# A change to a kernel

A Trainium2 kernel in Tile. Each change is traced through the code before it is run; then its result is given, and at the end why.

## The inputs

From the reference program:

~~~python
D_MODEL = 1024
BATCH = 1
SEQ = 1024
DEPTH = 2
CHUNK = 64
PAST_CHUNKS = 8
BAND = (PAST_CHUNKS + 1) * CHUNK
PAD = PAST_CHUNKS * CHUNK
N_LAYERS_A = DEPTH // 2
N_LAYERS_B = DEPTH - N_LAYERS_A
HEAD_DIM = 64
A_HEADS = D_MODEL // HEAD_DIM
A_WIDTH = A_HEADS * HEAD_DIM
MAX_REL = 128
B_HEADS = D_MODEL // (2 * HEAD_DIM)
B_WIDTH = B_HEADS * 2 * HEAD_DIM
ROT_DIM = HEAD_DIM // 4
ROPE_THETA = 500000.0
Q_BLOCK = 128
RMS_EPS = 1e-6
NEG_INF = -1e30
kernel_name = "yoco_chunked_relpos_diff_attention_trunk"
_drawn_inputs = setup_inputs
def setup_inputs(seed: int = 0) -> dict:
    key = jax.random.key(seed)
    ks = jax.random.split(key, 20)
    f32 = jnp.float32
    nrm = lambda k, shp, s: jax.random.normal(k, shp, f32) * s
    x = jax.random.normal(ks[0], (BATCH, SEQ, D_MODEL), f32)
    offset = jax.random.randint(ks[1], (BATCH, 1), 0, 64, dtype=jnp.int32) * CHUNK
    positions = (offset + jnp.arange(SEQ, dtype=jnp.int32)[None, :]).astype(jnp.int32)
    return {
        "x": x,
        "positions": positions,
        "a_norm_pre": 1.0 + nrm(ks[2], (N_LAYERS_A, D_MODEL), 0.01),
        "a_w_in": nrm(ks[3], (N_LAYERS_A, D_MODEL, 4 * A_WIDTH), D_MODEL ** -0.5),
        "a_rel_bias": nrm(ks[4], (N_LAYERS_A, A_HEADS, 2 * MAX_REL + 1), 0.5),
        "a_w_out": nrm(ks[5], (N_LAYERS_A, A_WIDTH, D_MODEL), A_WIDTH ** -0.5),
        "a_norm_post": 1.0 + nrm(ks[6], (N_LAYERS_A, D_MODEL), 0.01),
        "kv_norm": 1.0 + nrm(ks[7], (D_MODEL,), 0.01),
        "kv_w": nrm(ks[8], (D_MODEL, 2 * B_WIDTH), D_MODEL ** -0.5),
        "b_norm_pre": 1.0 + nrm(ks[9], (N_LAYERS_B, D_MODEL), 0.01),
        "b_w_in": nrm(ks[10], (N_LAYERS_B, D_MODEL, 2 * B_WIDTH), D_MODEL ** -0.5),
        "b_lambda_q1": nrm(ks[11], (N_LAYERS_B, HEAD_DIM), 0.1),
        "b_lambda_k1": nrm(ks[12], (N_LAYERS_B, HEAD_DIM), 0.1),
        "b_lambda_q2": nrm(ks[13], (N_LAYERS_B, HEAD_DIM), 0.1),
        "b_lambda_k2": nrm(ks[14], (N_LAYERS_B, HEAD_DIM), 0.1),
        "b_subln": 1.0 + nrm(ks[15], (N_LAYERS_B, 2 * HEAD_DIM), 0.01),
        "b_w_out": nrm(ks[16], (N_LAYERS_B, B_WIDTH, D_MODEL), B_WIDTH ** -0.5),
        "b_norm_post": 1.0 + nrm(ks[17], (N_LAYERS_B, D_MODEL), 0.01),
    }
def setup_inputs(seed=0):
    import zlib
    import numpy as np
    out = dict(_drawn_inputs(seed))
    spreads = {}
    factors = {'a_norm_pre': 3.009,
     'a_norm_post': 5.557,
     'kv_norm': 7.52,
     'b_norm_pre': 7.511,
     'b_subln': 8.0,
     'b_norm_post': 8.0}
    for name, (base, spread) in spreads.items():
        noise = np.random.default_rng([zlib.crc32(name.encode()), seed]).standard_normal(out[name].shape)
        drawn = base * np.exp(spread * noise) if base else spread * noise
        out[name] = __import__('jax').numpy.asarray(drawn.astype(out[name].dtype))
    for name, factor in factors.items():
        out[name] = (out[name] * factor).astype(out[name].dtype)
    return out
~~~

## The kernel

This version passes the check below. Parts that the changes do not touch are left out, as marked.

~~~python
import heapq
import math
from collections import defaultdict
from contextlib import ExitStack
import concourse.bass as bass
import concourse.tile as tile
from concourse import mybir
from concourse.masks import make_identity
from concourse._compat import with_exitstack
F32 = mybir.dt.float32
F32R = mybir.dt.float32r
BF16 = mybir.dt.bfloat16
# ... lines 13 to 18 left out
S = 1024
D = 1024
P = 128
NT = S // P
NC = D // P
AH = 16
NREL = 257
EPS = 1e-6
NEG = -1.0e30
# ... lines 28 to 42 left out
def bcast_rows(ap, n):
    return ap.broadcast_to([P, n])
class Ticks:
    def __init__(self):
        self.pos = self.seq = 0
# ... lines 48 to 50 left out
    def at(self, t, fn):
        self.pre[max(t, self.pos)].append(fn)
    def after(self, t, fn, rank=1):
        self._put(max(t, self.pos), fn, rank)
    def later(self, k, fn, rank=1):
        self._put(self.pos + k, fn, rank)
# ... lines 57 to 59 left out
    def tick(self, n):
        todo = self.pre[self.pos]
# ... lines 62 to 64 left out
        if self.filler is not None:
            for _ in range(n):
                if next(self.filler, self) is self:
                    self.filler = None
                    break
            more = self.filler is not None
        todo = self.post[self.pos]
        while todo:
            heapq.heappop(todo)[2]()
        self.pos += 1
        return more
    def run(self, n, per):
        for _ in range(n):
            self.tick(per)
    def drain(self, per):
        while self.tick(per):
            pass
# ... lines 82 to 96 stand in the diff
    w_out_b = b_w_out[0].rearrange("(c p) n -> p c n", p=P)
    rel = a_rel_rev[0]
    cp = ctx.enter_context(tc.tile_pool(name="const", bufs=1))
    mp = ctx.enter_context(tc.tile_pool(name="main", bufs=2))
    dp = ctx.enter_context(tc.tile_pool(name="scratch", bufs=1, space=DRAM))
    psS = ctx.enter_context(tc.tile_pool(name="psS", bufs=1, space=PSUM))
    psP = ctx.enter_context(tc.tile_pool(name="psP", bufs=2, space=PSUM))
    psT = ctx.enter_context(tc.tile_pool(name="psT", bufs=3, space=PSUM))
    psV = ctx.enter_context(tc.tile_pool(name="psV", bufs=1, space=PSUM))
    bias_t = dp.tile([AH, NT + 1, P, 640], F32, name="bias_t")
    rev = dp.tile([AH, 383], F32, name="rev")
    skew = [dp.tile([P * 383], F32, name=f"skew{h}") for h in range(AH)]
    otA = [dp.tile([D, 256], F32, name=f"otA{p}") for p in range(4)]
    otB = [dp.tile([D, 256], F32, name=f"otB{p}") for p in range(4)]
# ... lines 111 to 116 stand in the diff
    halfpi = cp.tile([P, 1], F32, name="halfpi")
    def st():
        return mp.tile([P, 1], F32, tag="st", name="st", bufs=20)
    def acc_tile():
        return psP.tile([P, 512], F32, tag="pp", name="acc")
    def tp_tile():
        return psT.tile([P, 512], F32, tag="tp", name="tp")
    def av_tile():
        return psV.tile([P, 512], F32, tag="av", name="av")
    def transpose(dst, src):
        T.transpose(dst, src, ident)
# ... lines 128 to 131 left out
    def rstd_of(sums, n):
        r = st()
        if len(sums) == 2:
            G.tensor_scalar(out=r, in0=sums[0], scalar1=sums[1], scalar2=1.0 / n, op0=ALU.add, op1=ALU.mult)
            G.tensor_scalar(out=r, in0=r, scalar1=1.0, scalar2=EPS, op0=ALU.mult, op1=ALU.add)
        else:
            G.tensor_scalar(out=r, in0=sums[0], scalar1=1.0 / n, scalar2=EPS, op0=ALU.mult, op1=ALU.add)
        G.tensor_tensor(out=r, in0=r, in1=mhalf, op=ALU.pow)
        return r
    def sumsq(src, dump):
        ss = st()
        A.activation(dump, src, AF.Square, accum_out=ss)
        return ss
    def hi_of(src, hi):
        A.copy(out=hi, in_=src)
    def lo_of(src, hi, lo):
        V.tensor_tensor(out=lo, in0=src, in1=hi.bitcast(F32), op=ALU.subtract)
    def w_tile(name):
        return mp.tile([P, NC, P], F32R, tag="w", name=name, bufs=6)
    def w_split(w):
        hi, lo = w_tile("whi"), w_tile("wlo")
        for k in range(2):
            c = slice(k * 4, k * 4 + 4)
            K.later(k, lambda c=c: hi_of(w[:, c, :], hi[:, c, :]), 2)
            K.later(k + 1, lambda c=c: lo_of(w[:, c, :], hi[:, c, :], lo[:, c, :]), 2)
        return hi, lo
    class Weights:
        def __init__(self, specs):
            self.specs, self.raw, self.cut = specs, {}, {}
        def load(self, k, queue=adma):
            if k < len(self.specs) and k not in self.raw:
                view, n = self.specs[k]
                self.raw[k] = w_tile("wst").bitcast(F32)
                queue(out=self.raw[k], in_=view[n])
        def ready(self, k):
            return k in self.cut
        def split(self, k):
            self.load(k + 1)
            self.cut[k] = w_split(self.raw[k])
    class Prepared:
        def __init__(self, specs):
            self.specs, self.cut, self.begun = specs, {}, set()
        def prepare(self, k):
            view, n, gain = self.specs[k]
            w = mp.tile([P, D], F32, tag="h", name="w", bufs=4)
            w3 = w.rearrange("p (c n) -> p c n", n=P)
            adma(out=w3, in_=view[n])
            def cut():
                hi = mp.tile([P, D], F32, tag="h", name="wh", bufs=4)
                for j in range(2):
                    c = slice(j * 512, j * 512 + 512)
                    K.later(j, lambda c=c: hi_of(w[:, c], hi[:, c].bitcast(F32R)), 2)
                    K.later(j + 1, lambda c=c: lo_of(w[:, c], hi[:, c].bitcast(F32R), w[:, c].bitcast(F32R)), 2)
                K.later(4, lambda: [dma(out=wcut[k][:, 0, :], in_=hi), dma(out=wcut[k][:, 1, :], in_=w)])
            def scaled(half):
                c = slice(half * 4, half * 4 + 4)
                G.tensor_tensor(out=w3[:, c, :], in0=w3[:, c, :],
                                in1=gain[:, c].unsqueeze(2).broadcast_to([P, 4, P]), op=ALU.mult)
            for half in range(2):
                K.later(6 + half, lambda half=half: scaled(half), 2)
            K.later(8, cut)
        def load(self, k, queue=adma):
            if k < len(self.specs) and k not in self.cut:
                self.cut[k] = w_tile("whi"), w_tile("wlo")
                for l in range(2):
                    queue(out=self.cut[k][l].bitcast(F32), in_=wcut[k][:, l, :].rearrange("p (c n) -> p c n", n=P))
        def ready(self, k):
            return k in self.begun
        def split(self, k):
            self.begun.add(k)
            self.load(k + 1)
    def mm_group(w, xT):
        hi, lo = w
        acc = acc_tile()
        for c in range(NC):
            T.matmul(acc, lhsT=hi[:, c, :], rhs=xT(0, c), start=(c == 0), stop=False)
            yield acc
            T.matmul(acc, lhsT=hi[:, c, :], rhs=xT(1, c), start=False, stop=False)
            yield acc
# ... lines 211 to 222 stand in the diff
                m += 1
                if m == 2 and n + 1 < len(seq):
                    k = 4 * seq[n + 1][0] + seq[n + 1][1]
                    if not W.ready(k):
                        W.split(k)
                if m == 24:
                    done(u, kind, half, acc)
# ... lines 230 to 285 stand in the diff
    pl = cp.tile([P, 8], I32, name="pl")
    p0h = cp.tile([P, 2], I32, name="p0h")
    dh = cp.tile([P, 8], F32, name="dh")
    dl = cp.tile([P, 8], F32, name="dl")
    p0f = cp.tile([P, 2], F32, name="p0f")
    fr = cp.tile([P, 8], F32, name="fr")
    dev = cp.tile([P, 1], F32, name="dev")
    V.tensor_scalar(out=ph, in0=pcol, scalar1=16, scalar2=None, op0=ALU.arith_shift_right)
    V.tensor_scalar(out=pl, in0=pcol, scalar1=65535, scalar2=None, op0=ALU.bitwise_and)
    V.tensor_scalar(out=p0h[:, 0:1], in0=p0, scalar1=16, scalar2=None, op0=ALU.arith_shift_right)
    V.tensor_scalar(out=p0h[:, 1:2], in0=p0, scalar1=65535, scalar2=None, op0=ALU.bitwise_and)
    V.tensor_copy(out=p0f, in_=p0h)
    V.tensor_copy(out=fr, in_=frame)
    V.tensor_copy(out=dh, in_=ph)
    V.tensor_copy(out=dl, in_=pl)
    V.tensor_scalar(out=dh, in0=dh, scalar1=p0f[:, 0:1], scalar2=65536.0, op0=ALU.subtract, op1=ALU.mult)
    V.scalar_tensor_tensor(out=dl, in0=dl, scalar=p0f[:, 1:2], in1=fr, op0=ALU.subtract, op1=ALU.subtract)
    V.tensor_tensor(out=dl, in0=dl, in1=dh, op=ALU.add)
    V.tensor_tensor(out=dl, in0=dl, in1=dl, op=ALU.mult)
    V.tensor_reduce(out=dev, in_=dl, axis=AX.X, op=ALU.max)
    fps = tp_tile()
    transpose(fps[0:1, 0:P], dev)
    flf = cp.tile([1, 1], F32, name="flf")
    fli = cp.tile([1, 1], I32, name="fli")
    V.tensor_reduce(out=flf, in_=fps[0:1, 0:P], axis=AX.X, op=ALU.max)
    V.tensor_scalar(out=flf, in0=flf, scalar1=1.0, scalar2=None, op0=ALU.min)
    V.tensor_copy(out=fli, in_=flf)
# ... lines 313 to 328 stand in the diff
    sub = cp.tile([P, 1], F32, name="sub")
    kvg = cp.tile([P, NC], F32, name="kvg")
    bng = cp.tile([P, NC], F32, name="bng")
    fq = cp.tile([P, 1], F32, name="fq")
    cells = {}
    def small_loads():
        lt = lp.tile([P, 512], F32, tag="g", name="lt", bufs=2)
        cells["lv"] = lv = lt[:, 0:256].rearrange("p (k n) -> p k n", n=64)
        cells["lprod"] = lt[:, 256:384].rearrange("p (k n) -> p k n", n=64)
        for k, a in enumerate((lq1, lk1, lq2, lk2)):
            dma(out=lv[:, k, :], in_=a.broadcast_to([P, 64]))
        dma(out=sub, in_=b_subln.rearrange("o p -> p o"))
        dma(out=kvg, in_=kv_norm.rearrange("(c p) -> p c", p=P))
        dma(out=bng, in_=b_norm_pre[0].rearrange("(c p) -> p c", p=P))
        dma(out=fq, in_=rope_freq)
    def small_work():
        lv, lprod = cells["lv"], cells["lprod"]
        V.tensor_tensor(out=lprod, in0=lv[:, 0::2, :], in1=lv[:, 1::2, :], op=ALU.mult)
        V.tensor_reduce(out=lsum, in_=lprod, axis=AX.X, op=ALU.add)
        A.activation(lsum, lsum, AF.Exp)
        V.tensor_scalar(out=nlam, in0=lsum[:, 1:2], scalar1=lsum[:, 0:1], scalar2=-LAM_INIT,
                        op0=ALU.subtract, op1=ALU.add)
        V.tensor_scalar(out=sub, in0=sub, scalar1=0.5 * (1.0 - LAM_INIT), scalar2=None, op0=ALU.mult)
    def bias_skew(h):
        dma(out=skew[h].rearrange("(o p x) -> o p x", o=1, x=383),
            in_=rev[h:h + 1].unsqueeze(1).broadcast_to([1, P, 383]))
    def bias_build(h, k):
        def part1():
            b = mp.tile([P, D], F32, tag="h", name="b", bufs=4)
            dma(out=b[:, 384:640], in_=skew[h][127:127 + P * 382].rearrange("(p x) -> p x", x=382)[:, 0:256])
            K.later(4 if h < 2 else 7, lambda: part2(b))
        def part2(b):
            V.tensor_copy(out=b[:, 0:384], in_=b[:, 384:385].broadcast_to([P, 384]))
            V.memset(b[64:128, 0:64], NEG)
            V.memset(b[0:64, 576:640], NEG)
            dma(out=bias_t[h, NT], in_=b[:, 0:640])
        K.later(k, lambda: bias_skew(h))
        K.later(k + 4, part1)
    def uT_dst(R, t):
        half, k = t // 4, (t % 4) * P
        return lambda hl, cg: R[:, half * 8 + cg * 4:half * 8 + cg * 4 + 4, hl * 512 + k:hl * 512 + k + P]
    def uT(R):
        return lambda half: lambda hl, c: R[:, half * 8 + c, hl * 512:(hl + 1) * 512]
    def transposed(u, cg, dst, spare=False):
        pt = acc_tile() if spare else tp_tile()
        for k in range(4):
            c = cg * 4 + k
            transpose(pt[:, k * P:(k + 1) * P], u[:, c * P:(c + 1) * P])
# ... lines 377 to 391 stand in the diff
        def ks(par):
            return R[:, par * 8 + 2:par * 8 + 4, :]
        def vv(par, half):
            return R[:, par * 8 + 4 + half, :].rearrange("p (b n) -> p b n", b=4)
        def pt(ring):
            ptc[0] += 1
            return R[:, ring[ptc[0] % len(ring)], :].rearrange("p (l n) -> p l n", l=2)
        return qq, ks, vv, pt
    qqA, ksA, vvA, ptA = slots_of(R2)
    qqB, ksB, vvB, ptB = slots_of(R1)
    ptc = [0]
    def halves(m):
        return slice(64 * m, 64 * m + 64), slice(64 - 64 * m, 128 - 64 * m)
    def split_q(src, qq, half, k):
        def lo():
            for m in range(2):
                r, o = halves(m)
                q = qq(half, m)
                lo_of(src[r, :], q[r, 0, :], q[r, 1, :])
                dma(out=q[o].bitcast(F32), in_=q[r].bitcast(F32))
        def hi():
            for m in range(2):
                r, o = halves(m)
                hi_of(src[r, :], qq(half, m)[r, 0, :])
        K.later(k, hi)
        K.later(k + 1, lo)
    def split_k(src, kt, k):
        def hi():
            for m in range(2):
                r, o = halves(m)
                hi_of(src[r, :], kt[r, m, :])
        def lo():
            for m in range(2):
                r, o = halves(m)
# ... lines 426 to 434 stand in the diff
                transpose(pt[:, b * P:(b + 1) * P], vt[:, b * P:(b + 1) * P])
            pv = view(pt)
# ... lines 437 to 448 stand in the diff
    gA = defaultdict(list)
# ... lines 450 to 465 stand in the diff
        w = (i + 1 - j0) * P
        c0 = P if w == 5 * P else 0
        for a, b in ((c0, min(512, c0 + w)), (512, c0 + w)):
            for l in range(2):
                if a < b:
                    T.matmul(sp[:, a:b], lhsT=q[:, l, (i % 4) * P:(i % 4 + 1) * P],
# ... lines 472 to 474 left out
    def scores(sp, add, w):
        s = lp.tile([P, 1024], F32, tag="s", name="s", bufs=4)
        mx = st()
        V.tensor_tensor_reduce(out=s[:, 0:w], in0=sp, in1=add, op0=ALU.add,
                               op1=ALU.min, scale=-0.125, scalar=BIG, accum_out=mx)
        return s, mx
    def expo(s, mx, w):
        sums = st()
        A.activation(s[:, 0:w], s[:, 0:w], AF.Exp, bias=mx, scale=-1.0, accum_out=sums)
        return sums
    def attA(u, base):
        par = u % 2
        for sidx in range(8):
            pr, hh = sidx // 2, sidx % 2
            attA_pair(u, par, pr, hh, base + 6 * sidx)
    avs = {}
    def attA_pair(u, par, pr, hh, t0):
        i0, i1 = 2 * pr, 2 * pr + 1
        sm = {}
        def head(i, t):
# ... lines 495 to 497 left out
            def load():
                bt = lp.tile([P, 1024], F32, tag="bb", name="bt", bufs=3)
                dma(out=bt[:, 640 - w:640],
                    in_=bias_t[2 * u + hh, bass.ds(flag * (i - NT) + NT, 1)]
                    .rearrange("o p c -> (o p) c")[:, 640 - w:640])
                cell["b"] = bt
            def mm():
                cell["sp"] = qk(qqA, ksA(par), hh, i, j0)
# ... lines 506 to 532 left out
        def batch(b, grp, t):
            def tr():
                tp = tp_tile()
                col = 0
                for j, iis in grp:
                    for i in iis:
                        s, j0 = sm[i]
                        transpose(tp[:, col:col + P], s[:, (j - j0) * P:(j - j0 + 1) * P])
                        col += P
                pt = ptA((14, 15, 6, 7) if u < 7 else (15, 14))
                K.later(0, lambda: hi_of(tp[:, 0:col], pt[:, 0, 0:col]))
                K.later(1, lambda: lo_of(tp[:, 0:col], pt[:, 0, 0:col], pt[:, 1, 0:col]), 0)
                K.at(K.pos + (4 if u < 7 else 3), lambda: av(pt))
            def av(pt):
# ... lines 547 to 550 left out
                for n_, (j, iis) in enumerate(grp):
# ... lines 552 to 554 left out
                    last = b == len(groups) - 1 and n_ == len(grp) - 1
# ... lines 556 to 581 left out
    def wout(view, R, n, k):
        def chunks(c):
            cs = slice(n * 512, (n + 1) * 512)
            w = mp.tile([P, 2, 512], F32, tag="h", name="w", bufs=4)
            adma(out=w, in_=view[:, c:c + 2, cs])
            hi = R[:, n * 8 + c:n * 8 + c + 2, 0:512]
            lo = R[:, n * 8 + c:n * 8 + c + 2, 512:1024]
# ... lines 589 to 593 left out
    class OutTiles:
        def __init__(self, src):
            self.src, self.raw, self.cut = src, {}, {}
        def load(self, t):
            if t < NT:
                src = self.src[t // 2]
                assert stored[src.name] == 8
                o = w_tile("oT").bitcast(F32)
                dma(out=o, in_=src.rearrange("(c p) n -> p c n", p=P)[:, :, (t % 2) * P:(t % 2 + 1) * P])
                self.raw[t] = o
        def split(self, t):
            o = self.raw[t]
            hi, lo = w_tile("ohi"), w_tile("olo")
            G.tensor_scalar(out=hi, in0=o, scalar1=1.0, scalar2=1.0, op0=ALU.mult, op1=ALU.mult)
            K.later(1, lambda: lo_of(o, hi, lo), 2)
            self.cut[t] = (hi, lo)
    OUT = [(0, 0), (1, 0), (0, 1), (1, 1)] + [(t, n) for t in range(2, NT) for n in range(2)]
    def out_stream(O, R, gpost, res, dst, more):
        ys, fin = {}, {}
        for gi, (t, n) in enumerate(OUT):
            hi, lo = O.cut[t]
# ... lines 615 to 637 left out
        yg = lp.tile([P, 512], F32, tag="px", name="yg", bufs=3)
        dump = lp.tile([P, 512], F32, tag="px", name="dump", bufs=3)
        ss = sumsq(y, dump)
        V.tensor_tensor(out=yg, in0=y, in1=g, op=ALU.mult)
        return yg, ss
    def finish(t, first, second, h, dst, more):
        def a():
            r = rstd_of([first[1], second[1]], D)
            def b(n):
                cs = slice(n * 512, (n + 1) * 512)
                V.scalar_tensor_tensor(out=h[:, cs], in0=(first, second)[n][0], scalar=r, in1=h[:, cs],
                                       op0=ALU.mult, op1=ALU.add)
                dma(out=dst[:, cs], in_=h[:, cs])
# ... lines 651 to 654 left out
    def trig_tables(step):
# ... lines 656 to 679 left out
        todo.append(ts(n, ang, -1.0, None, ALU.mult))
        todo.append(lambda: V.tensor_tensor(out=n, in0=n, in1=ang, op=ALU.min))
        todo.append(lambda: A.activation(n, n, AF.Sin, bias=halfpi, scale=1.0))
        todo.append(lambda: A.activation(ang, ang, AF.Sin))
        todo.append(lambda: put(0, n))
        todo.append(lambda: put(1, ang))
        todo.append(ts(na, ang, -1.0, None, ALU.mult))
# ... lines 687 to 690 left out
    def layer_b_tiles():
        for k, nm in enumerate(("cos", "sin")):
            rot[nm] = lp.tile([P, S], F32, tag="bb", name=nm, bufs=3)
            G.memset(rot[nm], 1.0 - k)
            for m in (0, 8, 64, 72):
                dma(out=rot[nm][m:m + 8, :], in_=trig[0 if k == 0 else 1 + (m % 64 == 0)])
        rot["mask"] = mask = lp.tile([P, S], BF16, tag="mask", name="mask", bufs=1)
        G.memset(mask, 0.0)
        G.memset(mask[0:64, S - 64:S], NEG)
        for k in range(2):
            rot[k] = lp.tile([P, 512], F32, tag=f"sw{k}", name=f"sw{k}", bufs=1)
            G.memset(rot[k], 0.0)
    swc = [0]
    def rope(acc, half, then):
        cs = slice(half * 512, (half + 1) * 512)
        xs = lp.tile([P, 512], F32, tag="px", name="xs", bufs=3)
        w = rot[swc[0] % 2]
        swc[0] += 1
        def a():
            A.copy(out=xs, in_=acc)
            for m in (0, 64):
                dma(out=w[m:m + 8, :], in_=xs[m + 8:m + 16, :])
                dma(out=w[m + 8:m + 16, :], in_=xs[m:m + 8, :])
        K.later(0, a)
        K.later(2, lambda: G.tensor_tensor(out=xs, in0=xs, in1=rot["cos"][:, cs], op=ALU.mult))
        K.later(3, lambda: G.tensor_tensor(out=w, in0=w, in1=rot["sin"][:, cs], op=ALU.mult))
        K.later(6, lambda: V.tensor_tensor(out=xs, in0=xs, in1=w, op=ALU.add))
        then(xs, 6 + 1)
    def doneB(u, kind, half, acc):
        par = u % 2
        if kind == 0:
# ... lines 722 to 728 stand in the diff
            gate(acc, gB[u])
# ... lines 730 to 736 stand in the diff
        def part(m, t):
            def mm():
                cell["sp"] = qk(qqB, ksB(par), m, i, 0)
            def red():
                cell[m] = scores(cell["sp"], rot["mask"][:, S - w:S], w)
            def ex():
                cell[m, "sum"] = expo(*cell[m], w)
            K.at(t, mm)
            K.after(t, red, 0)
            K.after(t + 1, ex, 1)
        def norm():
            cell["r0"] = inverse(cell[0, "sum"])
        def mix():
# ... lines 750 to 753 left out
            V.tensor_scalar(out=cell["nc"], in0=cell[0, "sum"], scalar1=r1, scalar2=nlam,
                            op0=ALU.mult, op1=ALU.mult)
            V.scalar_tensor_tensor(out=s0[:, 0:w], in0=s1[:, 0:w], scalar=cell["nc"], in1=s0[:, 0:w],
                                   op0=ALU.mult, op1=ALU.add)
        part(0, t0)
        part(1, t0 + 3)
        K.after(t0 + 5, norm)
        K.after(t0 + 6, mix, 1)
        nbat = (i + 4) // 4
        def batch(b, t):
            j0 = 4 * b
            nb = min(4, i + 1 - j0)
            def tr():
                tp = tp_tile()
                s0 = cell[0][0]
                for k in range(nb):
                    transpose(tp[:, k * P:(k + 1) * P], s0[:, (j0 + k) * P:(j0 + k + 1) * P])
                pt = ptB((14, 15, 6, 7))
                K.later(0, lambda: hi_of(tp[:, 0:nb * P], pt[:, 0, 0:nb * P]))
                K.later(1, lambda: lo_of(tp[:, 0:nb * P], pt[:, 0, 0:nb * P], pt[:, 1, 0:nb * P]), 0)
                K.at(K.pos + 4, lambda: av(pt))
            def av(pt):
# ... lines 776 to 779 left out
                for k in range(nb):
                    for l in range(2):
                        n = 256 - l * P
                        T.matmul(acc[:, 0:n], lhsT=pt[:, l, k * P:(k + 1) * P], rhs=vvB(par, b)[:, k, 0:n],
# ... lines 784 to 787 left out
        def close(acc):
            tt = lp.tile([P, 256], F32, tag="o", name="tt", bufs=3)
            r0 = cell["r0"]
            def c2():
                V.scalar_tensor_tensor(out=tt[:, 0:P], in0=acc[:, 0:P], scalar=r0, in1=tt[:, 0:P],
                                       op0=ALU.mult, op1=ALU.add)
            def c3():
                cell["r"] = rstd_of([sumsq(tt[:, 0:P], tt[:, P:256])], P)
            def c4():
                V.tensor_scalar(out=tt[:, P:256], in0=tt[:, 0:P], scalar1=cell["r"], scalar2=None, op0=ALU.mult)
            def c5():
                if i % 2 == 0:
                    avs["o"] = tp_tile()
# ... lines 801 to 803 left out
            def c6():
                pr = i // 2
                ot = lp.tile([P, 256], F32, tag="o", name="ot", bufs=3)
                V.scalar_tensor_tensor(out=ot, in0=avs["o"][:, 0:256], scalar=sub,
                                       in1=gB[u][pr // 2][:, (pr % 2) * 256:(pr % 2 + 1) * 256],
                                       op0=ALU.mult, op1=ALU.mult)
                store(otB[pr], u, ot)
            K.later(0, lambda: A.activation(tt[:, 0:P], acc[:, P:256], AF.Copy, scale=r0), 0)
# ... lines 812 to 814 left out
            K.at(K.pos + 7, c5)
# ... lines 816 to 818 left out
    def load_gpost(src):
        g = mp.tile([P, D], F32, tag="gbc", name="gbc", bufs=1)
        dma(out=g, in_=src.broadcast_to([P, D]))
        gpost[0] = g
    def next_norm(t, h):
        z = mp.tile([P, D], F32, tag="h", name="z", bufs=4)
        r = rstd_of([sumsq(h, z)], D)
        K.later(1, lambda: A.activation(z, h, AF.Copy, scale=r))
        for cg in range(2):
            K.at(K.pos + (6 + cg if t == NT - 1 else 8 + 2 * cg), lambda cg=cg: transposed(z, cg, uT_dst(R2, t)))
    WB = Prepared([(w, off + u, gn) for u in range(8)
                   for w, off, gn in ((w_kv, 0, kvg), (w_in_b, 0, bng), (w_kv, NC, kvg), (w_in_b, NC, bng))])
    OA, OB = OutTiles(otA), OutTiles(otB)
    def tile_of(ap):
        return lambda t: ap[t * P:(t + 1) * P, :]
    FILL = 4
    out_a = START + 390
    start_b = out_a + 96
    out_b = start_b + 393
    def program():
        yield from proj_stream(WA, uT(R1), doneA, 3, True)
# ... lines 840 to 853 stand in the diff
        attA(u, START + 48 * u + 24)
        attB(u, start_b + 48 * u + 24)
    K.after(START + 14, small_loads)
    K.after(START + 28, small_work)
    K.after(START + 60, lambda: trig_tables(2))
    K.after(START + 40, lambda: load_gpost(a_norm_post))
    K.after(start_b + 40, lambda: load_gpost(b_norm_post))
    for k in range(32):
        K.after(START + 30 + 21 * k // 2, lambda k=k: WB.prepare(k))
    K.after(start_b - 14, lambda: WB.load(0))
    K.after(start_b - 40, layer_b_tiles)
    K.after(start_b - 11, lambda: WB.split(0))
    for O, w, R, t0, lead in ((OA, w_out_a, R1, out_a, 6), (OB, w_out_b, R2, out_b, 7)):
        wout(w, R, 0, t0 - 19)
        wout(w, R, 1, t0 - 2)
# ... lines 869 to 875 stand in the diff
def general_bias(nc, tc, gp, positions, rel, bias_t):
    V = nc.vector
    dma = nc.scalar.dma_start
    kk = gp.tile([P, S], I32, name="kk")
    k2 = gp.tile([P, S], I32, name="k2")
    kh = gp.tile([P, 512 + S], F32, name="kh")
    kl = gp.tile([P, 512 + S], F32, name="kl")
    qi = gp.tile([P, 24], I32, name="qi")
    ph = gp.tile([P, NT], F32, name="ph")
    pl = gp.tile([P, NT], F32, name="pl")
# ... lines 886 to 892 stand in the diff
    dma(out=qi[:, 0:8], in_=positions.rearrange("o (i p) -> p (o i)", p=P))
    for k in (kh, kl):
        V.memset(k[:, 0:512], 0.0)
    V.tensor_scalar(out=k2, in0=kk, scalar1=16, scalar2=None, op0=ALU.arith_shift_right)
    V.tensor_copy(out=kh[:, 512:512 + S], in_=k2)
    V.tensor_scalar(out=k2, in0=kk, scalar1=65535, scalar2=None, op0=ALU.bitwise_and)
    V.tensor_copy(out=kl[:, 512:512 + S], in_=k2)
    V.tensor_scalar(out=qi[:, 8:16], in0=qi[:, 0:8], scalar1=16, scalar2=None, op0=ALU.arith_shift_right)
    V.tensor_scalar(out=qi[:, 16:24], in0=qi[:, 0:8], scalar1=65535, scalar2=None, op0=ALU.bitwise_and)
    V.tensor_copy(out=ph, in_=qi[:, 8:16])
    V.tensor_copy(out=pl, in_=qi[:, 16:24])
    with tc.For_i(0, NT, 1) as i:
        V.tensor_scalar(out=idx, in0=kh[:, bass.ds(i * P, 640)], scalar1=ph[:, bass.ds(i, 1)], scalar2=65536.0,
                        op0=ALU.subtract, op1=ALU.mult)
        V.scalar_tensor_tensor(out=idx, in0=kl[:, bass.ds(i * P, 640)], scalar=pl[:, bass.ds(i, 1)], in1=idx,
# ... lines 908 to 924 stand in the diff
def _rope_constants():
    import numpy as np
    inv = np.power(np.float32(500000.0), -np.arange(8, dtype=np.float32) * np.float32(2.0) / np.float32(16)).astype(np.float32)
    return np.repeat(inv, 16).reshape(P, 1)
def kernel(**inputs):
    import numpy as np
    import concourse.bacc as bacc
    from concourse.bass_utils import run_bass_kernel_spmd
    nc = bacc.Bacc("TRN2", target_bir_lowering=False, num_devices=1, dynamic_dma_scratch_size=1024)
    arrays, args = {}, []
    def add(name, a):
        a = np.ascontiguousarray(a)
        arrays[f"in_{name}_dram"] = a
        args.append(nc.dram_tensor(f"in_{name}_dram", a.shape, mybir.dt.from_np(a.dtype), kind="ExternalInput").ap())
    for name in _INS:
# ... lines 940 to 949 stand in the diff
    r = run_bass_kernel_spmd(nc, [arrays], core_ids=[0])
    return r.results[0]["out_0_dram"]
~~~

## The check

Each version is built for the chip and then run in the instruction-level simulator with its race detector on. The run must end, and the outputs must be finite and agree with the reference within bounds. A version can fail by a data race, a semaphore race, a deadlock, NaN or inf, wrong values, a read of memory that it has not written, or a refusal by the build. The simulator fills memory that was never written with NaN and refuses most reads of bytes that still belong to an earlier tile. Tile gives a tile its slot at its first write; tiles of one tag take their slots in the order in which the code first writes them, while other ready work may be reordered; a deadlock over slots is found when the kernel is built.

## Change 1, to the kernel above

~~~diff
--- before.py
+++ after.py
@@ -82,15 +82,16 @@
 @with_exitstack
 def trunk(ctx, tc, x, positions, a_norm_pre, a_w_in, a_rel_rev, a_w_out, a_norm_post,
           kv_norm, kv_w, b_norm_pre, b_w_in, lq1, lk1, lq2, lk2, b_subln, b_w_out,
-          b_norm_post, rope_freq, out):
+          b_norm_post, rope_freq, x_t, out):
     nc = tc.nc
     V, A, G, T = nc.vector, nc.scalar, nc.gpsimd, nc.tensor
     dma = nc.sync.dma_start
     adma = nc.scalar.dma_start
     K = Ticks()
     START = 5
-    AV = 4
+    RS = (START + 12, START + 23)
     x2 = x[0]
+    xT = x_t.rearrange("(c p) n -> p c n", p=P)
     o2 = out[0]
     w_in_a, w_kv, w_in_b = a_w_in, kv_w, b_w_in
     w_out_a = a_w_out[0].rearrange("(c p) n -> p c n", p=P)
@@ -111,6 +112,7 @@
     hsc = [dp.tile([P, D], F32, name=f"hsc{t}") for t in range(NT)]
     trig = dp.tile([3, 8, S], F32, name="trig")
     wcut = [dp.tile([P, 2, D], F32, name=f"wcut{k}") for k in range(32)]
+    R1 = cp.tile([P, 16, 1024], F32R, name="R1")
     ident = cp.tile([P, P], F32, name="ident")
     mhalf = cp.tile([P, 1], F32, name="mhalf")
     mone = cp.tile([P, 1], F32, name="mone")
@@ -211,12 +213,12 @@
             T.matmul(acc, lhsT=lo[:, c, :], rhs=xT(0, c), start=False, stop=(c == NC - 1))
             yield acc
     ORDER = ((0, 0), (1, 0), (0, 1), (1, 1), (2, 0), (3, 0), (2, 1), (3, 1))
-    def proj_stream(W, xT, done, slow, quarters=False):
+    def proj_stream(W, xT, done, slow, pair=False):
         seq = [(u, kind, half) for u in range(8) for kind, half in ORDER]
-        if quarters:
-            yield from mm_quarters(W, xT(0), done)
+        if pair:
+            yield from mm_pair(W, xT(0), done)
         for n, (u, kind, half) in enumerate(seq):
-            if quarters and n < 2:
+            if pair and n < 2:
                 continue
             m = 0
             for acc in mm_group(W.cut[4 * u + kind], xT(half)):
@@ -230,56 +232,50 @@
                 yield
                 if n >= 61 and m % slow == 0:
                     yield
-    def mm_quarters(W, xT, done):
+    def mm_pair(W, xT, done):
         accs = [acc_tile(), acc_tile()]
-        for part in range(2):
-            cs = slice(part * 256, part * 256 + 256)
+        for c in range(NC):
             for kind in range(2):
                 hi, lo = W.cut[kind]
-                m = 0
-                for c in range(NC):
-                    for w, l in ((hi, 0), (hi, 1), (lo, 0)):
-                        T.matmul(accs[kind][:, cs], lhsT=w[:, c, :], rhs=xT(l, c)[:, cs],
-                                 start=(m == 0), stop=(m == 23))
-                        m += 1
-                        if m == 24 and part == 1:
-                            done(0, kind, 0, accs[kind])
-                        if m % 2 == 0:
-                            yield
+                for w, l in ((hi, 0), (hi, 1), (lo, 0)):
+                    last = c == NC - 1 and w is lo
+                    T.matmul(accs[kind], lhsT=w[:, c, :], rhs=xT(l, c), start=(c == 0 and w is hi and l == 0), stop=last)
+                    if last:
+                        done(0, kind, 0, accs[kind])
+                    yield
     pcol = cp.tile([P, 8], I32, name="pcol")
     p0 = cp.tile([P, 1], I32, name="p0")
     dma(out=pcol, in_=positions.rearrange("o (p j) -> p (o j)", j=8))
     adma(out=p0, in_=positions[:, 0:1].broadcast_to([P, 1]))
     rr = cp.tile([AH, 383], F32, name="rr")
     adma(out=rr[:, 127:383], in_=rel[:, 0:256])
+    gcol = cp.tile([P, NC], F32, name="gcol")
+    adma(out=gcol, in_=a_norm_pre)
     lp = ctx.enter_context(tc.tile_pool(name="late", bufs=2))
-    xts = {}
-    def x_load(t):
-        if t < 4:
-            xts[t] = mp.tile([P, D], F32, tag="h", name="xt", bufs=4)
-        elif t < 7:
-            xts[t] = lp.tile([P, D], F32, tag="s", name="xt", bufs=4)
+    raw, nat = {}, {}
+    def raw_load(k):
+        raw[k] = (mp if k < 4 else lp).tile([P, 2, 512], F32, tag="h" if k < 4 else "s", name="raw", bufs=4)
+        c = 2 * (k % 4)
+        dma(out=raw[k], in_=xT[:, c:c + 2, (k // 4) * 512:(k // 4 + 1) * 512])
+    def nat_load(t):
+        if t % 4 == 3:
+            nat[t] = mp.tile([P, D], F32, tag="gbc", name="nat", bufs=1)
         else:
-            xts[t] = lp.tile([P, D], F32, tag="bb", name="xt", bufs=3)
-        dma(out=xts[t], in_=x2[t * P:(t + 1) * P, :])
-    x_load(0)
-    gbc = mp.tile([P, D], F32, tag="gbc", name="gbc", bufs=1)
-    dma(out=gbc, in_=a_norm_pre.broadcast_to([P, D]))
-    x_load(1)
+            nat[t] = lp.tile([P, D], F32, tag="bb", name="nat", bufs=3)
+        dma(out=nat[t], in_=x2[t * P:(t + 1) * P, :])
     WA = Weights([(w_in_a, kc * NC + u) for u in range(8) for kc in (1, 0, 2, 3)])
     WA.load(0, dma)
-    x_load(2)
-    x_load(3)
+    raw_load(0)
     WA.load(1, dma)
+    for k in range(1, 4):
+        raw_load(k)
+    for t in range(4):
+        nat_load(t)
     make_identity(nc, ident)
     ctx.enter_context(tc.manual_schedule())
     G.memset(mhalf, -0.5)
     G.memset(mone, -1.0)
     G.memset(halfpi, 0.5 * math.pi)
-    xr = {}
-    squares = lp.tile([P, D], F32, tag="bb", name="squares", bufs=3)
-    def x_rstd(t):
-        return rstd_of([sumsq(xts[t], squares)], D)
     frame = cp.tile([P, 8], I32, name="frame")
     G.iota(frame, pattern=[[1, 8]], base=0, channel_multiplier=8)
     ph = cp.tile([P, 8], I32, name="ph")
@@ -313,16 +309,33 @@
     V.tensor_scalar(out=rr[:, 127:383], in0=rr[:, 127:383], scalar1=8.0, scalar2=None, op0=ALU.mult)
     V.tensor_copy(out=rr[:, 0:127], in_=rr[:, 127:128].broadcast_to([AH, 127]))
     dma(out=rev, in_=rr)
-    for t in range(2):
-        xr[t] = x_rstd(t)
+    def raw_hi(k):
+        for j in range(2):
+            c = 2 * (k % 4) + j
+            A.activation(R1[:, (k // 4) * 8 + c, 0:512], raw[k][:, j, :], AF.Copy, scale=gcol[:, c:c + 1])
+    def raw_lo(k):
+        for j in range(2):
+            c = 2 * (k % 4) + j
+            r = R1[:, (k // 4) * 8 + c, :]
+            V.scalar_tensor_tensor(out=r[:, 512:1024], in0=raw[k][:, j, :], scalar=gcol[:, c:c + 1],
+                                   in1=r[:, 0:512].bitcast(F32), op0=ALU.mult, op1=ALU.subtract)
+    def w_now(k):
+        hi, lo = w_tile("whi"), w_tile("wlo")
+        for j in range(2):
+            c = slice(j * 4, j * 4 + 4)
+            hi_of(WA.raw[k][:, c, :], hi[:, c, :])
+            lo_of(WA.raw[k][:, c, :], hi[:, c, :], lo[:, c, :])
+        WA.cut[k] = (hi, lo)
+    w_now(0)
+    raw_hi(0)
+    raw_lo(0)
     warm = tp_tile()
-    for k in range(22):
+    for k in range(12):
         transpose(warm[:, (k % 4) * P:(k % 4 + 1) * P], ident)
     flag = nc.values_load(fli[0:1, 0:1], min_val=0, max_val=1)
     with tc.tile_pool(name="general", bufs=1) as gp, tc.If(flag > 0, preferred_fallthrough_block=False):
         general_bias(nc, tc, gp, positions, rel, bias_t)
     rp = ctx.enter_context(tc.tile_pool(name="resident", bufs=1))
-    R1 = rp.tile([P, 16, 1024], F32R, name="R1")
     R2 = rp.tile([P, 16, 1024], F32R, name="R2")
     lsum = cp.tile([P, 2], F32, name="lsum")
     nlam = cp.tile([P, 1], F32, name="nlam")
@@ -377,15 +390,24 @@
         pv = pt.rearrange("p (c n) -> p c n", n=P)
         K.later(0, lambda: hi_of(pv, dst(0, cg)), 0)
         K.later(1, lambda: lo_of(pv, dst(0, cg), dst(1, cg)), 0)
-    def norm_in(t, k):
-        def b():
-            xt = xts[t]
-            r = x_rstd(t) if t not in xr else xr[t]
-            K.later(1, lambda: V.scalar_tensor_tensor(out=xt, in0=xt, scalar=r, in1=gbc,
-                                                      op0=ALU.mult, op1=ALU.mult), 0)
-            for cg in range(2):
-                K.at(K.pos + 2 + (t > 1) + cg, lambda cg=cg: transposed(xt, cg, uT_dst(R1, t)))
-        K.after(k, b)
+    rs, rcol = {}, {}
+    def stat(t):
+        rcol[t] = rstd_of([sumsq(nat[t], nat[t])], D)
+    def row_scale(half):
+        rb = lp.tile([P, 512], F32, tag="px", name="rb", bufs=3)
+        rs[half] = lp.tile([P, 512], F32, tag=f"sw{half}", name="rs", bufs=1)
+        for k in range(4):
+            V.tensor_copy(out=rb[:, k * P:(k + 1) * P], in_=rcol[4 * half + k].broadcast_to([P, P]))
+        def tr():
+            pt = tp_tile()
+            for k in range(4):
+                transpose(pt[:, k * P:(k + 1) * P], rb[:, k * P:(k + 1) * P])
+            K.later(0, lambda: A.copy(out=rs[half], in_=pt), 0)
+        K.at(K.pos + 1, tr)
+    def unscaled(acc, half, k):
+        t = lp.tile([P, 512], F32, tag="px", name="t", bufs=3)
+        K.later(k, lambda: V.tensor_tensor(out=t, in0=acc, in1=rs[half], op=ALU.mult), 0)
+        return t
     def slots_of(R):
         def qq(half, head):
             return R[:, half * 8 + head, :].rearrange("p (l n) -> p l n", l=2)
@@ -426,9 +448,11 @@
                 lo_of(src[r, :], kt[r, m, :], kt[o, m, :])
         K.later(k, hi)
         K.later(k + 1, lo)
-    def v_tokens(acc, view, hi, lo):
+    def v_copy(acc):
         vt = lp.tile([P, 512], F32, tag="px", name="vt", bufs=3)
         K.later(0, lambda: A.copy(out=vt, in_=acc))
+        return vt
+    def v_tokens(vt, view, hi, lo):
         def tr():
             pt = tp_tile()
             for b in range(4):
@@ -437,12 +461,16 @@
             K.later(0, lambda: hi_of(pv, hi))
             K.later(1, lambda: lo_of(pv, hi, lo))
         K.at(K.pos + 2, tr)
-    def gate(acc, gl):
+    def gate(acc, gl, half=None):
         th = lp.tile([P, 512], F32, tag="px", name="th", bufs=3)
         g = lp.tile([P, 512], F32, tag="g", name="g", bufs=2)
         gl.append(g)
-        K.later(0, lambda: A.activation(th, acc, AF.Tanh, scale=0.5))
-        K.later(1, lambda: V.scalar_tensor_tensor(out=g, in0=th, scalar=1.0, in1=acc, op0=ALU.add, op1=ALU.mult))
+        k = 0
+        if half is not None:
+            K.later(0, lambda acc=acc: V.tensor_tensor(out=g, in0=acc, in1=rs[half], op=ALU.mult), 0)
+            acc, k = g, 1
+        K.later(k, lambda: A.activation(th, acc, AF.Tanh, scale=0.5))
+        K.later(k + 1, lambda: V.scalar_tensor_tensor(out=g, in0=th, scalar=1.0, in1=acc, op0=ALU.add, op1=ALU.mult))
     def store(dst, u, ot):
         dma(out=dst[u * P:(u + 1) * P, :], in_=ot)
         stored[dst.name] += 1
@@ -450,16 +478,17 @@
     gB = defaultdict(list)
     def doneA(u, kind, half, acc):
         par = u % 2
+        k = max(0, RS[half] + kind - K.pos) if u == 0 and kind < 2 else 0
         if kind == 0:
-            split_k(acc, ksA(par)[:, :, half * 512:half * 512 + 512], 0)
+            split_k(unscaled(acc, half, k), ksA(par)[:, :, half * 512:half * 512 + 512], k + 1)
         elif kind == 2:
             v = vvA(par, half).rearrange("p b (h l n) -> p b h l n", h=2, l=2)
-            v_tokens(acc, lambda pt: pt.rearrange("p (b h n) -> p b h n", b=4, h=2),
+            v_tokens(unscaled(acc, half, 0), lambda pt: pt.rearrange("p (b h n) -> p b h n", b=4, h=2),
                      v[:, :, :, 0, :], v[:, :, :, 1, :])
         elif kind == 1:
-            split_q(acc, qqA, half, 0)
+            split_q(unscaled(acc, half, k), qqA, half, k + 1)
         else:
-            gate(acc, gA[u])
+            gate(acc, gA[u], half)
     def qk(qq, ks, head, i, j0):
         sp = psS.tile([P, 1024], F32, tag="sp", name="sp")
         q = qq(i // 4, head)
@@ -722,7 +751,7 @@
             rope(acc, half, lambda xs, k: split_k(xs, ksB(par)[:, :, half * 512:half * 512 + 512], k))
         elif kind == 2:
             v = vvB(par, half).rearrange("p b (l n) -> p b l n", l=2)
-            v_tokens(acc, lambda pt: pt.rearrange("p (b n) -> p b n", b=4), v[:, :, 0, :], v[:, :, 1, :])
+            v_tokens(v_copy(acc), lambda pt: pt.rearrange("p (b n) -> p b n", b=4), v[:, :, 0, :], v[:, :, 1, :])
         elif kind == 1:
             rope(acc, half, lambda xs, k: split_q(xs, qqB, half, k))
         else:
@@ -730,7 +759,7 @@
     def attB(u, base):
         par = u % 2
         for i in range(NT):
-            attB_block(u, par, i, base + 6 * i + (max(0, 2 - i) if u == 0 else 0))
+            attB_block(u, par, i, base + 6 * i + (max(0, 4 - i) if u == 0 else 0))
     def attB_block(u, par, i, t0):
         w = (i + 1) * P
         cell = {}
@@ -840,14 +869,23 @@
         yield from out_stream(OA, R1, gpost, tile_of(x2), lambda t: hsc[t], next_norm)
         yield from proj_stream(WB, uT(R2), doneB, 2)
         yield from out_stream(OB, R2, gpost, lambda t: hsc[t], tile_of(o2), None)
-    for t in range(4, NT):
-        x_load(t)
-    for t in range(4):
-        norm_in(t, (0, 1, 2, 4)[t])
-    K.after(1, lambda: WA.split(0))
-    K.after(4, lambda: [WA.load(2, dma), WA.split(1)])
+    w_now(1)
+    for k in range(4, 8):
+        raw_load(k)
+    WA.load(2, dma)
     for t in range(4, 8):
-        norm_in(t, START + (1, 3, 5, 7)[t - 4])
+        nat_load(t)
+    for k in range(1, 4):
+        raw_hi(k)
+        raw_lo(k)
+    for t in range(8):
+        K.after((START + 1, START + 2, START + 3, START + 4, START + 13, START + 15, START + 17, START + 18)[t],
+                lambda t=t: stat(t))
+    for k in range(4, 8):
+        K.after(START + k + 3, lambda k=k: raw_hi(k))
+        K.after(START + k + 3, lambda k=k: raw_lo(k))
+    for half in range(2):
+        K.after(RS[half] - 3, lambda half=half: row_scale(half), 0)
     for h in range(AH):
         K.after(START + (1 if h < 2 else 48 * (h // 2) + 8 * (h % 2) - 12), lambda h=h: bias_build(h, 0))
     for u in range(8):
@@ -869,7 +907,7 @@
         K.after(t0 - lead, lambda O=O: O.load(0))
         K.after(t0 - lead + 1, lambda O=O: O.load(1))
         K.after(t0 - 3, lambda O=O: O.split(0))
-    K.run(START, 0)
+    K.pos = START
     K.filler = program()
     K.drain(FILL)
     K.run(20, 0)
@@ -886,7 +924,7 @@
     idx = gp.tile([P, 640], F32, name="idx")
     msk = gp.tile([P, 640], F32, name="msk")
     cnt = gp.tile([P, 1], F32, name="cnt")
-    acc = gp.tile([P, AH, 640], F32, name="acc")
+    acc = gp.tile([P, 8, 640], F32, name="acc")
     tab = gp.tile([P, AH, NREL], F32, name="tab")
     dma(out=kk, in_=positions.broadcast_to([P, S]))
     dma(out=tab, in_=rel.unsqueeze(0).broadcast_to([P, AH, NREL]))
@@ -908,17 +946,18 @@
                                op0=ALU.subtract, op1=ALU.add)
         V.tensor_scalar(out=idx, in0=idx, scalar1=128.0, scalar2=-128.0, op0=ALU.min, op1=ALU.max)
         V.tensor_scalar(out=idx, in0=idx, scalar1=128.0, scalar2=None, op0=ALU.add)
-        V.memset(acc, 0.0)
-        V.memset(cnt, 0.0)
-        with tc.For_i(0, NREL, 1) as t:
-            V.tensor_scalar(out=msk, in0=idx, scalar1=cnt, scalar2=8.0, op0=ALU.is_equal, op1=ALU.mult)
-            V.tensor_scalar(out=cnt, in0=cnt, scalar1=1.0, scalar2=None, op0=ALU.add)
-            for h in range(AH):
-                V.scalar_tensor_tensor(out=acc[:, h, :], in0=msk, scalar=tab[:, h, bass.ds(t, 1)],
-                                       in1=acc[:, h, :], op0=ALU.mult, op1=ALU.add)
-        V.memset(acc[64:128, :, 0:64], NEG)
-        V.memset(acc[0:64, :, 576:640], NEG)
-        dma(out=bias_t[:, bass.ds(i, 1)].rearrange("h o p c -> (o p) h c"), in_=acc)
+        for h0 in (0, 8):
+            V.memset(acc, 0.0)
+            V.memset(cnt, 0.0)
+            with tc.For_i(0, NREL, 1) as t:
+                V.tensor_scalar(out=msk, in0=idx, scalar1=cnt, scalar2=8.0, op0=ALU.is_equal, op1=ALU.mult)
+                V.tensor_scalar(out=cnt, in0=cnt, scalar1=1.0, scalar2=None, op0=ALU.add)
+                for h in range(8):
+                    V.scalar_tensor_tensor(out=acc[:, h, :], in0=msk, scalar=tab[:, h0 + h, bass.ds(t, 1)],
+                                           in1=acc[:, h, :], op0=ALU.mult, op1=ALU.add)
+            V.memset(acc[64:128, :, 0:64], NEG)
+            V.memset(acc[0:64, :, 576:640], NEG)
+            dma(out=bias_t[h0:h0 + 8, bass.ds(i, 1)].rearrange("h o p c -> (o p) h c"), in_=acc)
 _INS = ["x", "positions", "a_norm_pre", "a_w_in", "a_rel_bias", "a_w_out", "a_norm_post",
         "kv_norm", "kv_w", "b_norm_pre", "b_w_in", "b_lambda_q1", "b_lambda_k1",
         "b_lambda_q2", "b_lambda_k2", "b_subln", "b_w_out", "b_norm_post"]
@@ -940,10 +979,13 @@
         a = np.asarray(inputs[name])
         if name == "a_rel_bias":
             a = a[:, :, ::-1]
+        if name == "a_norm_pre":
+            a = a.reshape(NC, P).T
         if name in ("a_w_in", "kv_w", "b_w_in"):
             a = a.reshape(NC, P, -1, P).transpose(2, 1, 0, 3)
         add(name, a)
     add("rope_freq", _rope_constants())
+    add("x_t", np.asarray(inputs["x"])[0].T)
     args.append(nc.dram_tensor("out_0_dram", (1, S, D), F32, kind="ExternalOutput").ap())
     with tile.TileContext(nc) as tc:
         trunk(tc, *args)
~~~

### Trace

1. Hunks in order.
 - Signature and constants: `x_t` and `RS` come in, `AV` goes, and `xT` views x transposed.
 - `R1` moves from pool `resident` to `const`.
 - `mm_quarters` becomes `mm_pair`, with full 512-column matmuls on two `pp` banks.
 - `gcol` is added. `raw` tiles use tags `h` and `s`; `nat` tiles use `bb` and `gbc`.
 - `raw_hi`, `raw_lo` and `w_now` are added, and the warm transposes drop to 12.
 - `norm_in` becomes `stat`, `row_scale` and `unscaled`, on tags `px`, `sw0`, `sw1`, `st` and `tp`.
 - `v_tokens` is split from `v_copy`; `gate` and `doneA` scale by `rs`; `attB` shifts.
 - Startup events are redone, with `K.pos = START`.
 - `general_bias` handles 8 heads per pass. The host transposes `a_norm_pre` and adds `x_t`.

2. Do the arguments match? The host appends `rope_freq`, then `x_t`, then out, and the signature ends `rope_freq, x_t, out`. `xT` maps feature c*128+p to [p,c,n]. `a.reshape(NC, P).T` gives [128,8] holding g[c*128+p], the shape of `gcol`. The parameter `xT` in `mm_group` and `mm_pair` shadows the outer view, while `raw_load` takes the outer one, as needed.

3. Is the arithmetic equal? hi = round(x*g) and lo = x*g - hi. The projection gives [feature, token], so rstd may multiply columns afterwards. `rb` holds rcol[token] across 128 columns; its transpose puts rstd[token] on every partition, k*128 onward. All four kinds pass through `rs`: kinds 0, 1 and 2 by `unscaled`, kind 3 in `gate`. In `gate` the first lambda binds the old acc by default argument, and the later ones see `acc = g`, as intended.

4. R1 coverage. raw k=0..3 writes slots 0..7, columns 0:512 and 512:1024; k=4..7 writes slots 8..15. `uT` reads half*8+c at hl*512, which matches. The k=0..3 writes are emitted before the stream. The k=4..7 writes come after ticks START+7..START+10, hi before lo at equal rank. Half 1 is first read at START+12, so every byte has a writer.

5. `mm_pair` by hand: 48 matmuls, 4 per tick, START..START+11. Start is set only for c=0, hi, l=0; stop only for c=7, lo. The two groups sit in separate banks, so neither clears the other's bits. Kind 0 ends at matmul 45 and kind 1 at 48, both in tick START+11. Thus k=1 and k=2, and the multiplies come at START+12 and START+13. Is rs[0] ready? stat 0..3 run at START+1..+4, `row_scale(0)` at START+9, and its transpose and copy at START+10. Ready.

6. Half 1: n=2 runs START+12..17 with k=6, multiply at START+23. n=3 ends at START+23 with k=1, multiply at START+24. stat 4..7 run at START+13, 15, 17, 18; `row_scale(1)` at START+20; copy at START+21. This precedes both reads.

7. Can `pp` (2 slots) deadlock? n=2's first matmul is emitted in tick START+12 before the multiply that frees n=0's bank, so PE waits on VectorE. That multiply needs rs[0], whose transposes are earlier on PE, and the ScalarE copy behind them. Earlier VectorE work (raw_lo, bias copies) needs only ScalarE and DMAs. No edge returns to the blocked matmul. n=3 at START+18 takes n=1's bank, free at START+13. n=4 at START+24 takes the bank freed at START+23.

8. Can the `nat` slots deadlock? nat 0,1,2 fill `bb` and nat 3 fills `gbc`. `nat_load(4..7)` is emitted on the sync queue before any `stat`, so it waits there for stat 0..3 on ScalarE. ScalarE work ahead of those is the raw_hi and hi_of work, fed by raw_load(0..3) and WA.load(0), (1), all earlier. raw_load(4..7) and WA.load(2) also precede the blocked DMAs. The first bias DMAs queue behind, but stat 0..3 do not use them. The wait resolves.

9. Other tags. `w` has 6 slots: wst0, wst1 and two cut pairs fill it, and wst2 takes wst0's slot after w_now(0). At START+18 wst3 takes wst1's slot; whi2 and wlo2 take cut 0's, whose last matmul was START+17. `h`: raw 0..3 end with raw_lo before bias tiles. `s`: raw 4..7 end by START+10, before attention at START+24. `st`: 16 tiles against 20. `px`: rb0, t0, t1, rb1, t2, t3 come at START+9, 12, 13, 20, 23, 24, each held at most about two ticks. `sw`: rs ends with layer A, before rot is written near start_b-40.

10. Space is tight, so in bytes: R1+R2 131072, w 24576, h 16384, gbc 4096, s 16384, bb 12288, px 6144, g 4096, o 3072, mask 2048, sw 4096 make 224256. rr 1536, ident 512, st 640 and about 24 small tiles 768 give 227712, against 229376-1024=228352. Only `gcol`, 32 bytes, is new. During the If, general needs 8192+12288+160+5120+32+20480+16448=62720 beside R1, under the 65536 that R2 later takes. Shrinking `acc` to 8 heads is what makes it fit.

11. Operand rules. `raw_hi` is a ScalarE copy with a [P,1] scale. `unscaled` has one PSUM and one SBUF input on VectorE. split_k's lo now reads two SBUF inputs, both at partitions r, thus one quadrant, with output at o. The Trainium skill's VectorE page ties the hang to inputs starting in different quadrants; these do not.

12. Timing of consumers. K and Q for u=0, half 0, are cut by START+15, before START+24. Half 1 is cut by START+26, and query blocks 4 and up start near START+48. V keeps its timing. The gate finishes one tick later, START+37 for u=0; the attention closing lines that read it are left out, but two heads with transposes and av precede it. `attB` blocks for u=0 start at 4, 9, 14, 19, 24, the same spacing of 5 as before, still in order.

13. Leftovers. `AV`, `gbc`, `xr` and `norm_in` have no printed reader remaining. No event was placed before START, so setting `K.pos` skips nothing. In general_bias, each h0 pass resets acc and cnt, indexes `h0 + h`, and stores its own 8 heads.

14. Weighing: no certain fault appears. The riskiest access is the multiply that frees n=0's bank after n=2 asks for it, closed by rs[0] being copied at START+10 from transposes earlier on PE. Next are the nat slot waits and the thin space margin. The forecast is a pass.

Verdict before the run: it passes the check (chance of passing: 80 in 100).

### Result

The version passed the check.

## Why change 1 passed

A near version read memory that it had not written, or went out of bounds:

~~~text
RuntimeError: Attempt to read data for sbuf tensor g_779 (id: 126) accessed memory that's uninitialized
~~~

From that version to this one:

~~~diff
--- before.py
+++ after.py
@@ -468,5 +468,5 @@
         k = 0
         if half is not None:
-            K.later(0, lambda: V.tensor_tensor(out=g, in0=acc, in1=rs[half], op=ALU.mult), 0)
+            K.later(0, lambda acc=acc: V.tensor_tensor(out=g, in0=acc, in1=rs[half], op=ALU.mult), 0)
             acc, k = g, 1
         K.later(k, lambda: A.activation(th, acc, AF.Tanh, scale=0.5))
~~~

The place most easily broken is `gate`, which now rebinds a name after queuing a function that uses it. `K.later` only stores the lambda; it runs at a later point of the tick, after `gate` has returned. With `half` given, `gate` queues the multiply and then executes `acc, k = g, 1`. In this version `lambda acc=acc:` takes the PSUM tile when the lambda is made, so the multiply reads the projection and is the first write of `g`. The tanh and the closing `scalar_tensor_tensor` look `acc` up when they run and rightly find the scaled `g`.

The near version differs only in that default argument. There the multiply also finds `acc` equal to `g`, so it reads `g` as `in0` before anything has written it. The message names `g_779` as uninitialized, which fits the tile made with `name="g"`. The rule is Python's late binding of closure names, visible in the code; the message confirms the read. In `unscaled` no default is needed, since `acc` is never rebound there, and `doneB` calls `gate` without `half`, so the rebinding is skipped.

On a chip. No chip run of this version is shown, and a pass in the simulator leaves that open.

The trace in hindsight. The forecast was right. Step 3 decided it: "the first lambda binds the old acc by default argument". Step 7 is false in "Earlier VectorE work (raw_lo, bias copies) needs only ScalarE and DMAs": the `row_scale` copies read `rcol`, which GpSimd writes in `rstd_of`. Step 8 is false in "ScalarE work ahead of those is the raw_hi and hi_of work": the `adma` loads of `p0`, `rr` and `gcol` and the loads that `general_bias` issues with `nc.scalar.dma_start` sit on that queue too, and `raw_hi` also reads `gcol`. Step 12 is false in "the same spacing of 5 as before": the old starts were 2, 7, 12, 18, 24. The pass settles the slot waits of steps 7 and 8 and the space doubt of step 10 for the build. Step 10's small-tile total was estimated, and step 12's gate consumer rested on left-out lines.

To carry over. When a function queues lambdas and later rebinds a name that they use, check for each lambda whether it takes the value when made or when run, and whether the tile it then reads has been written.
